# A change to a kernel

A Trainium2 kernel in raw Bass. Each change is traced through the code before it is run; then its result is given, and at the end why.

## The inputs

From the reference program:

~~~python
D_MODEL = 1024
BATCH = 1
SEQ = 256
DEPTH = 1
N_META = 16
D_SSD = D_MODEL
D_CONF = D_MODEL
D_MIX = D_SSD + D_CONF
SSD_HEADDIM = 64
SSD_HEADS = D_SSD // SSD_HEADDIM
SSD_GROUPS = 4
SSD_HPG = SSD_HEADS // SSD_GROUPS
SSD_STATE = 128
SSD_CONV = 4
SSD_CHUNK = 128
D_XBC = D_SSD + 2 * SSD_GROUPS * SSD_STATE
CONF_KERNEL = 31
D_IN = D_SSD + D_XBC + SSD_HEADS + 2 * D_CONF
PEER_HEADS = 8
PEER_NKEYS = 128
PEER_EXPERTS = PEER_NKEYS * PEER_NKEYS
PEER_DKEY = 256
PEER_TOPK = 16
PEER_BLOCK = 256
EPS = 1e-5
DEPTH_2 = 2
CHUNK = 64
Q_BLOCK = 128
N_MIXERS = 3
NEG_INF = -1e30
REL_BUCKETS = 32
REL_MAX_DIST = 128
REL_HEADS = 16
D_FF = 2816
A_HEADS = 8
A_HD = 64
A_VD = 2 * A_HD
B_HEADS = 16
B_Q_RANK = 256
B_KV_RANK = 256
B_VD = 64
IDX_HEADS = 8
IDX_DIM = 64
TOPK_MAX = 256
C_Q_HEADS = 16
C_KV_HEADS = 2
C_GROUP = C_Q_HEADS // C_KV_HEADS
C_HD = 64
WINDOW = 128
WINDOW_CHUNKS = -(-WINDOW // CHUNK)
C_BEHIND = WINDOW_CHUNKS * CHUNK
_drawn_inputs = setup_inputs
def setup_inputs(seed=0):
    out = dict(first_inputs(seed))
    for name, value in second_inputs(seed + 1).items():
        if name != "x":
            out[name + "_2"] = value
    return out
def setup_inputs(seed=0):
    import zlib
    import numpy as np
    out = dict(_drawn_inputs(seed))
    spreads = {}
    factors = {'ssd_D': 2.938, 'conf_ln_b': 2.92, 'b_q_norm_2': 8.0}
    for name, (base, spread) in spreads.items():
        noise = np.random.default_rng([zlib.crc32(name.encode()), seed]).standard_normal(out[name].shape)
        drawn = base * np.exp(spread * noise) if base else spread * noise
        out[name] = __import__('jax').numpy.asarray(drawn.astype(out[name].dtype))
    for name, factor in factors.items():
        out[name] = (out[name] * factor).astype(out[name].dtype)
    return out
~~~

## The kernel

This version passes the check below. Parts that the changes do not touch are left out, as marked.

~~~python
from contextlib import ExitStack
import numpy as np
import concourse.bass as bass
from concourse import mybir
F32 = mybir.dt.float32
F32R = mybir.dt.float32r
BF16 = mybir.dt.bfloat16
U32 = mybir.dt.uint32
ALU = mybir.AluOpType
ACT = mybir.ActivationFunctionType
AX = mybir.AxisListType.X
P = 128
D = 1024
KD = D // P
SEQ = 256
META = 16
T = META + SEQ
RING = 4
FF_CHUNKS = 2816 // P
# ... lines 20 to 26 left out
HEADS = 16
# ... lines 28 to 33 left out
TILE_1 = META + P
TILE_W = TILE_1 + T
REL = 528
UW = T + P
BUCKETS = 32
GATED_AT = HEADS * TILE_W + 4 * T + TILE_W + 3 * REL + HEADS * P + HEADS
PHASES = [
# ... lines 41 to 43 left out
    ("ffn1_in", 44, 8, 44, 4), ("ffn1_out", 24, 8, 8, 4),
# ... lines 45 to 51 left out
UNIT0, OUT0, UNITS, SPLIT0 = {}, {}, {}, {}
_u = _o = _v = 0
for _name, _units, _m, _outs, _nb in PHASES:
    UNIT0[_name], OUT0[_name], UNITS[_name], SPLIT0[_name] = _u, _o, _units, _v
    assert _u % RING == 0
# ... lines 57 to 75 left out
def shape_constants():
# ... lines 77 to 91 left out
    see = [np.where(chunk[None, :w] <= chunk[META + P * t:META + P * (t + 1), None], 0, NEG)
           for t, w in ((0, TILE_1), (1, T))]
    mask = np.concatenate(see, axis=1).astype(np.float32)
    rel = np.arange(REL) - (T - 1)
    n = np.abs(rel)
    half, exact = BUCKETS // 2, BUCKETS // 4
    large = exact + (np.log(np.maximum(n, 1).astype(np.float32) / np.float32(exact))
                     / np.float32(np.log(128 / exact)) * np.float32(half - exact)).astype(np.int32)
    bucket = np.where(rel > 0, half, 0) + np.where(n < exact, n, np.minimum(large, half - 1))
    onehot = (np.arange(BUCKETS)[:, None] == bucket[None, :]).astype(np.float32)
    return con, mask, onehot
def build(nc, a, out):
    h_spill = nc.dram_tensor("h_spill", (P, KD, SEQ), F32, kind="Internal").ap()
    bias_rows = nc.dram_tensor("bias_rows", (HEADS, P * REL), F32, kind="Internal").ap()
    with ExitStack() as ctx:
        def sb(name, shape, dt=F32):
            return ctx.enter_context(nc.sbuf_tensor(name, shape, dt))
        def sem(name):
            return ctx.enter_context(nc.semaphore(name))
# ... lines 111 to 133 left out
        ps = ctx.enter_context(nc.psum_tensor("ps", [P, 8, 512], F32))
# ... lines 135 to 140 left out
        class Carve:
            def __init__(self, base, size):
                self.base, self.at, self.size = base, 0, size
            def __call__(self, *shape):
                n = int(np.prod(shape))
                v = self.base[:, self.at:self.at + n]
                self.at += n
                assert self.at <= self.size, (self.at, self.size)
# ... lines 149 to 153 left out
        def bc(v, axis, n):
            shape = list(v.shape)
            shape.insert(axis, n)
            return v.unsqueeze(axis).broadcast_to(shape)
        def at(v, i):
# ... lines 159 to 164 left out
        acc_free = sem("acc_free")
# ... lines 166 to 177 left out
                count[0] += 1
                ins.then_inc(step, 1)
                if last or count[0] > 1:
                    eng.wait_ge(step, count[0] if last else count[0] - 1)
            return link, relay
# ... lines 183 to 188 stand in the diff
                    pass
        big = sb("big", [P, P * SEQ])
        m1 = Carve(big, P * SEQ)
        glu = m1(KD, CONF_TAPS - 1 + T)
        pair_at = m1.at
        pair_a, pair_g = m1(2, T), m1(2, T)
        state_at = m1.at
        raw = m1(4, SSD_TAPS - 1 + T)
        conv = m1(4, T)
        xbc = m1(16, T)
        z = m1(KD, SEQ)
        mix = m1(16, SEQ)
        y = mix[:, 0:KD, :]
        conf = mix[:, KD:2 * KD, :]
        hw_mix = m1(KD, T)
        w_dt = m1(KD, HEADS)
        dt_rows = m1(12, T)
        dt_tok = m1(3, 2 * HEADS)
        cum = m1(3, 3 * HEADS)
        dta_rows = m1(2, HEADS * P)
# ... lines 209 to 214 stand in the diff
        cs_c = m1(2, 512)
        m1.at = pair_at
# ... lines 217 to 222 stand in the diff
        q_t = m2(16, SEQ)
        keys_t = m2(16, KEYS)
        SAFE = m2.at // SEQ // RING
        scores = m2(2, HEADS, KEYS)
        rt = Carve(router, KD * T)
# ... lines 228 to 233 left out
        ht = Carve(hots, KD * T)
        hot_b, hot_a = ht(8, P), ht(8, P)
        zeros = ht(1, P)[:, 0, :]
        m3 = Carve(big, P * SEQ)
        bias = m3(HEADS, TILE_W)
# ... lines 239 to 249 stand in the diff
        p_t0, p_t1 = m3(2, T), m3(2, SEQ + P)
        o_a = m3(KD, T)
        small = m3(1, 80)
        m3.at = top
        lat = m3(4, T)
        k_idx = m3(1, T)
        w_idx = m3(1, SEQ)
        w_tok = m3(2, 8)
        q_idx = m3(4, SEQ)
        q_abs = m3(2 * HEADS, SEQ)
        soft_b = m3(2, TILE_W)
        pb_0, pb_1 = m3(2, SEQ), m3(2, SEQ + P)
        relu = m3(2, TILE_W)
        sel = m3(1, TILE_W)
        top8 = m3(1, 16)
        small_b = m3(1, 64)
        g_b = m3(1, 2)
        v_b = m3(3, D)
        o_b = m3(KD, SEQ)
        sel_bf = sb("sel_bf", [P, TILE_W], BF16)
# ... lines 270 to 284 left out
        keys_loaded, s_mm, s_done, xn_ready = [
            sem(n) for n in ("keys_loaded", "s_mm", "s_done", "xn_ready")]
        gate_in, gate_exp, route_done, route_turned = [
            sem(n) for n in ("gate_in", "gate_exp", "route_done", "route_turned")]
        gates_mm, gated_hid, y_acc = sem("gates_mm"), sem("gated_hid"), sem("y_acc")
# ... lines 290 to 297 stand in the diff
        lam_in, lam_mm, lam_exp = sem("lam_in"), sem("lam_mm"), sem("lam_exp")
        logits_mm, soft_in, soft_exp, p_ready, p_turned, p_copied, o_mm, o_copied = [
            sem(n) for n in ("logits_mm", "soft_in", "soft_exp", "p_ready", "p_turned", "p_copied", "o_mm", "o_copied")]
        o_sq, o_stat, o_std, o_ready = sem("o_sq"), sem("o_stat"), sem("o_std"), sem("o_ready")
# ... lines 302 to 307 left out
        b_logits, b_soft_in, b_exp, b_p_ready, b_turned, b_copied, b_o_mm, b_o_ready = [
            sem(n) for n in ("b_logits", "b_soft_in", "b_exp", "b_p_ready", "b_turned", "b_copied", "b_o_mm", "b_o_ready")]
        part_mm, score_step = sem("part_mm"), sem("score_step")
        hi_done = sem("hi_done")
# ... lines 312 to 318 stand in the diff
        def part_high(eng, name, it, c):
            u = UNIT0[name] + c
            eng.wait_ge(slot_loaded[u % RING], (it + (u // RING + 1)) * 16)
            nc.scalar.activation(w_hi[:, u % RING, :], ring[:, u % RING, :], ACT.Copy).then_inc(hi_done, 1)
        def part_low(eng, name, it, c):
            u, v = UNIT0[name] + c, SPLIT0[name] + c
# ... lines 325 to 327 left out
        def column(row, tok):
            if isinstance(tok, int):
                return slot_t[:, row, tok:tok + 1]
            return slot_t[:, row, bass.ds(tok, 1)]
        CHUNKS = [(0, META), (META, P), (META + P, P)]
        @block.sync
        def _(sp):
            def load_unit(name, i, s):
# ... lines 336 to 338 left out
                sp.dma_start(ring[:, s, 0:m * c], src.rearrange("p k c -> p (k c)")).then_inc(slot_loaded[s], 16)
            def stream(name, first=0, last=None):
                u0, n = UNIT0[name], UNITS[name]
                with sp.Fori(first, last or n // RING) as it:
                    for s in range(RING):
                        sp.wait_ge(unit_done, it * RING + (u0 + s - RING + 1))
                        load_unit(name, it * RING + s, s)
            sp.dma_start(h[:, :, META:T], a["x"]).then_inc(h_loaded, 16)
            sp.dma_start(h[:, :, 0:META], a["meta"]).then_inc(h_loaded, 16)
            sp.dma_start(vec[:, :], a["vec"]).then_inc(vec_loaded, 16)
# ... lines 349 to 354 stand in the diff
            for name in ("xbc", "z", "mix_out"):
                stream(name)
            sp.wait_ge(hw_ready, 8 * NORM["peer"] + 8)
            sp.dma_start(keys_t.rearrange("p k c -> p (k c)"), a["keys"]).then_inc(keys_loaded, 16)
            sp.wait_ge(acc_free, OUT0["mix_out"] + KD)
            sp.dma_start(h_spill, h[:, :, META:T]).then_inc(h_spilled, 16)
            stream("query")
            stream("down")
            stream("up", 0, 1)
            sp.wait_ge(route_turned, 1)
            sp.wait_ge(h_spilled, 16)
# ... lines 366 to 376 stand in the diff
            for i, (part, n) in enumerate([(p, k) for p, n in (("b_lat", 4), ("b_idx", 1), ("b_uq", 9), ("b_uv", 2))
                                           for k in range(n)]):
                u = UNIT0["b_in"] + i
                sp.wait_ge(unit_done, u - RING + 1)
                load_unit(part, n, u % RING)
            for name in ("b_out", "ffn4_in", "ffn4_out"):
                stream(name)
            sp.wait_ge(acc_free, OUT0["ffn4_out"] + KD)
            sp.dma_start(out, h[:, :, META:T]).then_inc(stored, 16)
            sp.wait_ge(stored, 16)
        @block.tensor
        def _(pe):
            def acc_bank(b, n):
                return ps[:, b, 0:n]
            def whole(u_it, s, bank_out, rhs, k0=0, start=True, stop=True):
                pe.wait_ge(slot_loaded[s], u_it * 16)
                for k in range(KD):
                    last = nc.tensor.matmul(bank_out, ring[:, s, k * P:(k + 1) * P], rhs(k0 + k),
                                            start=start and k == 0, stop=stop and k == KD - 1)
                last.then_inc(unit_done, 1)
            def split(units, b, bank_out, hi, lo, m=KD, k0=0, start=True, stop=True):
                pe.wait_ge(split_done, units)
                for k in range(m):
                    w = slice(k * P, (k + 1) * P)
                    nc.tensor.matmul(bank_out, w_hi[:, b, w], hi(k0 + k), start=start and k == 0, stop=False)
                    nc.tensor.matmul(bank_out, w_hi[:, b, w], lo(k0 + k), start=False, stop=False)
                    last = nc.tensor.matmul(bank_out, ring_lo[:, b, w], hi(k0 + k), start=False, stop=stop and k == m - 1)
                last.then_inc(unit_done, 1)
# ... lines 405 to 412 left out
            def bank_wait(name, i, banks):
                o = OUT0[name] + i
                if o >= 4:
                    pe.wait_ge(acc_free, o - banks + 1 if i >= banks else o - 3 if name in ("xbc", "z") else OUT0[name])
            def straight(name, i, parts, n, banks=4):
                bank_wait(name, i, banks)
                u = UNIT0[name] + i
                split(SPLIT0[name] + i + 1, u % RING, acc_bank(i % banks, n), *parts)
            def loop_8(name, parts, n):
                u0, o0 = SPLIT0[name], OUT0[name]
                pe.wait_ge(acc_free, o0)
                with pe.Fori(0, UNITS[name] // RING) as it:
                    for s in range(RING):
                        pe.wait_ge(acc_free, it * 4 + (o0 + s - 3))
                        split(it * 4 + (u0 + s + 1), s, acc_bank(s, n), *parts)
            def loop_3(name, parts, n):
                u0, o0 = SPLIT0[name], OUT0[name]
                pe.wait_ge(acc_free, o0)
                with pe.Fori(0, UNITS[name] // 12) as it:
                    for s in range(12):
                        if s % 3 == 0:
                            pe.wait_ge(acc_free, it * 4 + (o0 + s // 3 - 3))
                        split(it * 12 + (u0 + s + 1), s % RING, acc_bank(s // 3, n), *parts,
                              m=(KD, KD, FF_CHUNKS - 2 * KD)[s % 3], k0=KD * (s % 3), start=s % 3 == 0, stop=s % 3 == 2)
            def loop_pair(name, rhs, n):
                u0, o0 = UNIT0[name], OUT0[name]
                pe.wait_ge(acc_free, o0)
                with pe.Fori(0, UNITS[name] // RING) as it:
                    for s in range(RING):
                        if s % 2 == 0:
                            pe.wait_ge(acc_free, it * 2 + (o0 + s // 2 - 1))
# ... lines 444 to 449 stand in the diff
            for k in range(KD):
                last = nc.tensor.matmul(ps[0:HEADS, 5, 0:T], w_dt[:, k, :], hw_mix[:, k, :], start=k == 0, stop=k == KD - 1)
# ... lines 452 to 457 stand in the diff
                        last = nc.tensor.transpose(ps[0:n, 6, at0:at0 + HEADS], dt_rows[0:HEADS, row, t0:t0 + n],
                                                   ident[0:HEADS, 0:HEADS])
                last.then_inc(dt_turned, 1)
            def cumulate():
# ... lines 462 to 469 left out
            def turn_chunk(c):
                t0, n = CHUNKS[c]
                pe.wait_ge(xbc_ready, 16)
                for half in range(2):
                    if c >= 1:
                        pe.wait_ge(xdt_done, 2 * (c - 1) + half + 1)
                    for i in range(4):
                        last = nc.tensor.transpose(ps[0:n, 5 + half, i * P:(i + 1) * P], xbc[:, 4 * half + i, t0:t0 + n], ident)
# ... lines 478 to 577 left out
            for t in range(2):
                for b in range(4):
                    i = 4 * t + b
                    pe.wait_ge(acc_free, OUT0["query"] + (16 if t else 4 * b + 4))
# ... lines 582 to 609 left out
            pe.wait_ge(acc_free, OUT0["ffn1_in"])
            pe.wait_ge(gated_hid, SEQ // 4)
            for b in range(4):
                nc.tensor.matmul(ps[:, b, :], zeros, bc(zeros, 1, 4), start=True, stop=False, skip_group_check=True)
            with pe.Fori(0, UNITS["up"] // RING) as it:
                for s in range(RING):
                    b = s % PARTS
                    pe.wait_ge(split_done, it * 4 + (SPLIT0["up"] + s + 1))
# ... lines 618 to 620 left out
                        for weight, part in ((w_hi, b), (w_hi, 2 + b), (ring_lo, b)):
                            last = nc.tensor.matmul(ps[:, j // 2, (j % 2) * SEQ:(j % 2 + 1) * SEQ], weight[:, s, w],
                                                    hid_parts[:, part, :], start=False, stop=False, skip_group_check=True)
                    last.then_inc(unit_done, 1)
            for b in range(4):
# ... lines 626 to 640 stand in the diff
                pe.wait_ge(hw_ready, 8 * n)
# ... lines 642 to 657 stand in the diff
            for e in range(16):
                straight("a_in", e, normed(0), T)
            for i in range(16):
                pe.wait_ge(qk_sq, i + 1)
                if i >= 2:
# ... lines 663 to 669 left out
            for half in range(2):
                for c, (t0, n) in enumerate(CHUNKS):
                    i = 3 * half + c
                    pe.wait_ge(acc_free, OUT0["a_in"] + 16 + 4 * half + 4)
                    if i >= 2:
                        pe.wait_ge(v_copied, i - 1)
                    for j in range(4):
                        last = nc.tensor.transpose(ps[0:n, 5 + i % 2, j * P:(j + 1) * P], v_a[:, 4 * half + j, t0:t0 + n], ident)
                    last.then_inc(v_turned, 1)
            def a_logits(i):
# ... lines 680 to 682 left out
                if i == 0:
                    pe.wait_ge(qk_ready, 16)
                    pe.wait_ge(acc_free, OUT0["a_out"])
# ... lines 686 to 688 left out
                nc.tensor.matmul(ps[:, b, 0:TILE_1], q[:, META:TILE_1], k[:, 0:TILE_1], start=True, stop=True)
                nc.tensor.matmul(ps[:, b, TILE_1:TILE_W], q[:, TILE_1:T], k, start=True, stop=True)
                nc.tensor.matmul(ps[0:META, b, TILE_W:TILE_W + META], q[:, 0:META], k[:, 0:META],
                                 start=True, stop=True).then_inc(logits_mm, 1)
            def a_value(hd):
# ... lines 694 to 700 left out
                nc.tensor.transpose(ps[0:META, 4, 0:META], w[0:META, TILE_W:TILE_W + META], ident[0:META, 0:META])
                nc.tensor.transpose(ps[0:META, 4, META:TILE_1], w[:, 0:META], ident)
                nc.tensor.transpose(ps[0:META, 4, TILE_1:T], w[:, TILE_1:TILE_1 + META], ident).then_inc(p_turned, 1)
                nc.tensor.transpose(ps[:, 5, 0:P], w[:, META:TILE_1], ident)
                nc.tensor.transpose(ps[:, 5, P:2 * P], w[:, TILE_1 + META:TILE_1 + META + P], ident)
                nc.tensor.transpose(ps[:, 5, 2 * P:3 * P], w[:, TILE_1 + META + P:TILE_W], ident).then_inc(p_turned, 1)
# ... lines 707 to 716 left out
                nc.tensor.matmul(o[:, TILE_1:T], v_tok[:, 2, e], p_t1[:, hd % 2, SEQ:SEQ + P], start=False, stop=True).then_inc(o_mm, 1)
# ... lines 718 to 729 left out
            for e in range(KD):
                bank_wait("a_out", e, 4)
                u = UNIT0["a_out"] + e
                whole(u // RING + 1, u % RING, acc_bank(e % 4, T), lambda k: o_a[:, k, :])
            ffn(2, 0)
            ffn(3, 0)
# ... lines 736 to 739 left out
            u, o = UNIT0["b_in"] + 4, OUT0["b_in"] + 4
# ... lines 741 to 761 left out
            pe.wait_ge(acc_free, OUT0["b_in"] + 6)
# ... lines 763 to 766 left out
            def up_q(j):
                u = UNIT0["b_in"] + 5 + j
                pe.wait_ge(slot_loaded[u % RING], (u // RING + 1) * 16)
                for b in range(4):
                    o = OUT0["b_in"] + 6 + 4 * j + b
# ... lines 772 to 781 left out
            pe.wait_ge(acc_free, OUT0["b_in"] + 10)
            for i in range(8):
# ... lines 784 to 788 left out
                nc.tensor.matmul(ps[:, b, 0:TILE_1], q[:, 0:P], k[:, 0:TILE_1], start=True, stop=True)
                nc.tensor.matmul(ps[:, b, TILE_1:TILE_W], q[:, P:SEQ], k, start=True, stop=True).then_inc(idx_mm, 1)
# ... lines 791 to 808 left out
            for c, (t0, n) in enumerate(CHUNKS):
                for half in range(2):
                    o = OUT0["b_in"] + 42 + 2 * c + half
                    pe.wait_ge(acc_free, o - 3)
                    for k in range(2):
                        last = nc.tensor.matmul(ps[0:n, (2 + 2 * c + half) % 4, :], lat[:, 2 + k, t0:t0 + n],
                                                ring[:, (u + k) % RING, half * 512:(half + 1) * 512], start=k == 0, stop=k == 1)
                    if (c, half) == (2, 1):
# ... lines 817 to 819 left out
            def b_logit(hd):
                if hd == 0:
                    pe.wait_ge(sel_ready, 1)
                    pe.wait_ge(qa_ready, 2 * HEADS)
                    pe.wait_ge(acc_free, OUT0["b_out"])
# ... lines 825 to 827 left out
                for t, (c0, n) in enumerate(((0, TILE_1), (TILE_1, T))):
# ... lines 829 to 833 left out
            def b_value(hd):
# ... lines 835 to 837 left out
                else:
                    pe.wait_ge(acc_free, OUT0["b_out"])
# ... lines 840 to 842 left out
                nc.tensor.transpose(ps[0:META, 4, P:SEQ], w[:, TILE_1:TILE_1 + META], ident).then_inc(b_turned, 1)
                nc.tensor.transpose(ps[:, 5, 0:P], w[:, META:TILE_1], ident)
                nc.tensor.transpose(ps[:, 5, P:2 * P], w[:, TILE_1 + META:TILE_1 + META + P], ident)
                nc.tensor.transpose(ps[:, 5, 2 * P:3 * P], w[:, TILE_1 + META + P:TILE_W], ident).then_inc(b_turned, 1)
# ... lines 847 to 862 left out
            for e in range(KD):
                bank_wait("b_out", e, 4)
                u = UNIT0["b_out"] + e
                whole(u // RING + 1, u % RING, acc_bank(e % 4, SEQ), lambda k: o_b[:, k, :])
            ffn(4, META)
        @block.vector
        def _(dve):
# ... lines 870 to 889 left out
            def add_pair(name, base, c0):
                for j in range(KD):
                    dve.wait_ge(unit_done, UNIT0[name] + 2 * j + 2)
                    V_.tensor_tensor(h[:, j, c0:T], ps[:, j % 2, 0:T - c0], h[:, j, c0:T], ALU.add).then_inc(acc_free, 1)
                    dve.wait_ge(acc_free, OUT0[name] + j + 1)
                    gain(base, j, c0)
            def add_three(name, base, c0):
                for e in range(UNITS[name]):
# ... lines 898 to 902 left out
                    if base is not None or e + 2 < UNITS[name]:
                        low(name, e + 2)
                    if e % 3 == 2 and base is not None:
                        dve.wait_ge(acc_free, OUT0[name] + j + 1)
                        gain(base, j, c0)
            def add_single(name, base, c0):
                for j in range(KD):
                    V_.tensor_tensor(h[:, j, c0:T], result(name, j, T - c0), h[:, j, c0:T], ALU.add).then_inc(acc_free, 1)
                    dve.wait_ge(acc_free, OUT0[name] + j + 1)
# ... lines 912 to 961 left out
            def xbc_event(i):
                s = i % 4
                V_.tensor_tensor(raw[:, s, SSD_TAPS - 1:], result("xbc", i, T), rstd[:, :], ALU.mult).then_inc(acc_free, 1)
                dve.wait_ge(acc_free, OUT0["xbc"] + i + 1)
# ... lines 966 to 974 left out
            def copy_dt():
# ... lines 976 to 979 left out
                for c in range(2):
                    V_.tensor_copy(dta_rows[:, c, :].rearrange("p (h l) -> p h l", l=P),
                                   bc(dt_tok[:, 1 + c, HEADS:2 * HEADS], 2, P)).then_inc(dta_spread, 1)
# ... lines 983 to 987 left out
            def scale_x(c):
                n = CHUNKS[c][1]
                for half in range(2):
                    dve.wait_ge(turned, (3 * c if c < 2 else 6) + half + 1)
                    V_.tensor_tensor(xdt[0:n, c, half * 512:(half + 1) * 512].rearrange("p (h d) -> p h d", d=64),
                                     ps[0:n, 5 + half, :].rearrange("p (h d) -> p h d", d=64),
                                     bc(dt_tok[0:n, c, half * 8:half * 8 + 8], 2, 64), ALU.mult).then_inc(xdt_done, 1)
            def keep_state(c):
                dve.wait_ge(state_mm, c + 1)
                for half in range(2):
                    dst = state[:, c, half * 512:(half + 1) * 512]
                    if c == 0:
                        ins = V_.tensor_copy(dst, ps[:, 5 + half, :])
                    else:
                        link(V_.tensor_tensor(dst.rearrange("p (h d) -> p h d", d=64),
                                              state[:, 0, half * 512:(half + 1) * 512].rearrange("p (h d) -> p h d", d=64),
                                              bc(cum[:, 1, 2 * HEADS + 8 * half:2 * HEADS + 8 * half + 8], 2, 64), ALU.mult))
                        ins = V_.tensor_tensor(dst, dst, ps[:, 5 + half, :], ALU.add)
                ins.then_inc(state_done, 1)
                dve.wait_ge(state_done, c + 1)
            def decay_in(i):
# ... lines 1009 to 1013 left out
                link(V_.tensor_tensor(dst, ps[:, 5 + i % 2, :].rearrange("p (r l) -> p r l", l=P),
                                      bc(cum[:, c, 4 * g:4 * g + 4], 2, P), ALU.add))
                V_.tensor_tensor(dst, dst, bc(C("causal"), 1, 4), ALU.add).then_inc(dec_in, 1)
            def decay_out(i):
                dve.wait_ge(dec_done, i + 1)
                dst = dec_l[:, i % 2, :].rearrange("p (r l) -> p r l", l=P)
                V_.tensor_tensor(dst, dst, bc(ps[:, 2 + i % 2, 0:P], 1, 4), ALU.mult).then_inc(m_done, 1)
# ... lines 1021 to 1073 left out
            for half in range(2):
                dve.wait_ge(gstd_done, half + 1)
                for g in (2 * half, 2 * half + 1):
# ... lines 1077 to 1101 left out
            def lookup(dst, place, table, pick):
                step(V_.tensor_tensor(pick, bc(place, 2, TOPK), bc(C("iota", TOPK), 1, TOPK), ALU.is_equal))
                step(V_.tensor_tensor(pick, pick, bc(table, 1, TOPK), ALU.mult))
# ... lines 1105 to 1115 left out
            for t in range(2):
                dve.wait_ge(s_done, 4 * t + 4)
                for hd in range(PEER_HEADS):
                    for half in range(2):
                        top16(top_v[:, half, :], top_i[:, half, :], scores[:, t, 2 * hd + half, :])
                    step(V_.tensor_copy(top_f[:, :, :], top_i[:, :, :]))
                    step(V_.tensor_tensor(cand, bc(top_v[:, 0, :], 2, TOPK), bc(top_v[:, 1, :], 1, TOPK), ALU.add))
# ... lines 1123 to 1137 left out
            with dve.Fori(ahead[0] // RING, UNITS["down"] // RING) as it:
# ... lines 1139 to 1144 left out
            V_.tensor_tensor(g3, g3, bc(sums, 2, TOPK), ALU.mult).then_inc(route_done, 1)
            dve.wait_ge(route_turned, 1)
            flat = slot_t.rearrange("p a t -> p (a t)")
# ... lines 1148 to 1160 left out
            dve.wait_ge(acc_free, OUT0["up"])
# ... lines 1162 to 1170 left out
            def hidden_low(it, c):
                dve.wait_ge(hid_hi_done, it * 4 + (c + 1))
                b = c % PARTS
                V_.tensor_tensor(hid_parts[:, 2 + b, :], at(hid, it * 4 + c), hid_parts[:, b, :].bitcast(F32),
# ... lines 1175 to 1177 left out
            with dve.Fori(0, UNITS["up"] // RING - 1) as it:
# ... lines 1179 to 1181 left out
            for s in range(UNITS["up"] - RING, UNITS["up"]):
                low("up", s + 2)
                if s + 2 < UNITS["up"]:
# ... lines 1185 to 1187 left out
            for j in range(KD):
                V_.tensor_tensor(h[:, j, META:T], ps[:, j // 2, (j % 2) * SEQ:(j % 2 + 1) * SEQ], h[:, j, META:T],
                                 ALU.add).then_inc(h_ready, 1)
            invert("final", META)
            dve.wait_ge(meta_loaded, 16)
# ... lines 1193 to 1200 stand in the diff
            def ffn(f, c0, base):
                g0 = FF_CHUNKS * (f - 1)
                invert(f"ffn{f}", c0)
                name = f"ffn{f}_in"
                u0 = UNIT0[name]
                with dve.Fori(0, FF_CHUNKS // 2) as it:
                    for s in range(RING):
# ... lines 1208 to 1212 left out
                        if s % 2:
                            n = g0 + p + 1
                            dve.wait_ge(acc_free, it * 4 + (OUT0[name] + s + 1))
# ... lines 1216 to 1219 left out
                            hi = at(gated_hi, it * 2 + p)[:, c0:T]
                            V_.tensor_copy(hi, up_a[:, p, c0:T]).then_inc(gated_hi_done, 1)
                            dve.wait_ge(gated_hi_done, it * 2 + n)
                            V_.tensor_tensor(at(gated_lo, it * 2 + p)[:, c0:T], up_a[:, p, c0:T], hi.bitcast(F32),
                                             ALU.subtract).then_inc(gated_ready, 1)
                add_three(f"ffn{f}_out", base, c0)
            ffn(1, 0, VEC["ln_mix"])
# ... lines 1227 to 1240 left out
            for e in range(16):
# ... lines 1242 to 1244 left out
                if e == 0:
                    dve.wait_ge(acc_free, OUT0["a_in"] + 16)
                V_.scalar_tensor_tensor(x, x, g, o_a[:, e % 8, :], ALU.mult, ALU.mult).then_inc(qk_ready, 1)
            for e in range(16, 24):
                V_.tensor_tensor(v_a[:, e - 16, :], result("a_in", e, T), rstd[:, :], ALU.mult).then_inc(acc_free, 1)
                if e + 2 < UNITS["a_in"]:
# ... lines 1251 to 1254 left out
            dve.wait_ge(bias_ready, 1)
            RANGES = ((0, TILE_1, P), (TILE_1, TILE_W, P), (TILE_W, TILE_W + META, META))
            def stat_cols(hd, m):
                return 16 + 24 * (hd % 2) + 12 * m
            def soft_start(i):
# ... lines 1260 to 1265 left out
                for r, (a0, a1, rows) in enumerate(RANGES):
                    b0 = a0 if r < 2 else META
                    ins = V_.tensor_tensor_reduce(s[0:rows, a0:a1], ps[0:rows, i % 4, a0:a1],
                                                  bias[0:rows, 8 * m + hd, b0:b0 + a1 - a0], 1.0, TAKEN, ALU.add, ALU.max,
# ... lines 1270 to 1307 left out
            ffn(2, 0, VEC["ln_ffn1"] + KD)
            ffn(3, 0, VEC["ln_mix"] + KD)
            invert("b", 0)
            o0 = OUT0["b_in"]
# ... lines 1312 to 1341 left out
            TILES = ((0, TILE_1), (TILE_1, TILE_W))
# ... lines 1343 to 1367 left out
            for c, (t0, n) in enumerate(CHUNKS):
                for half in range(2):
                    i = 2 * c + half
# ... lines 1371 to 1374 left out
                    V_.tensor_copy(v_b[0:n, c, half * 512:(half + 1) * 512], ps[0:n, (2 + i) % 4, :]).then_inc(acc_free, 1)
            link(V_.tensor_tensor(sel[:, 0, :], sel[:, 0, :], mask[:, 0, :], ALU.add))
# ... lines 1377 to 1383 left out
            def b_start(hd):
# ... lines 1385 to 1388 left out
                for t, (a0, a1) in enumerate(TILES):
                    ins = V_.tensor_tensor_reduce(soft_b[:, hd % 2, a0:a1], ps[:, hd % 4, a0:a1], bias[:, hd, a0:a1],
# ... lines 1391 to 1414 left out
            ffn(4, META, None)
        @block.scalar
        def _(act):
# ... lines 1418 to 1422 left out
            def root(norm, c0, eps_value):
                n = NORM[norm]
                act.wait_ge(stat_ready, n + 1)
                A_(std[:, c0:T], ps[:, 4, c0:T], ACT.Sqrt, bias=eps[eps_value]).then_inc(std_ready, 1)
# ... lines 1427 to 1435 left out
            act.wait_ge(dt_exp, 1)
            A_(R(3), R(2), ACT.Exp, scale=-1.0).then_inc(dt_exp, 1)
            A_(dt_rows[0:HEADS, 9, 0:1], V("a_log", 0, HEADS), ACT.Exp).then_inc(dt_exp, 1)
            act.wait_ge(dt_u, 1)
# ... lines 1440 to 1445 stand in the diff
            def xbc_silu(i):
                act.wait_ge(xconv_ready, i + 1)
                A_(xbc[:, i, :], conv[:, i % 4, :], ACT.Silu).then_inc(xbc_ready, 1)
            for e in range(16):
# ... lines 1450 to 1465 left out
            def z_silu(e):
                act.wait_ge(acc_free, OUT0["z"] + e + 1)
# ... lines 1468 to 1474 left out
            for e in range(8):
# ... lines 1476 to 1478 left out
                if e < 2:
                    n = CHUNKS[e][1]
                    act.wait_ge(turned, 3 * e + 3)
                    A_(b_tok[0:n, e, :], ps[0:n, 7, :], ACT.Copy).then_inc(btok_done, 1)
# ... lines 1483 to 1493 left out
            A_(gate_std[:, 0:2, :].rearrange("p g t -> p (g t)"), ps[:, 5, :], ACT.Sqrt, bias=eps[EPS_1]).then_inc(gstd_done, 1)
            act.wait_ge(gstat, 4)
            A_(gate_std[:, 2:4, :].rearrange("p g t -> p (g t)"), ps[:, 6, :], ACT.Sqrt, bias=eps[EPS_1]).then_inc(gstd_done, 1)
            act.wait_ge(var_mm, 1)
            A_(std[:, 0:SEQ], ps[:, 2, 256:512], ACT.Sqrt, bias=eps[EPS_1]).then_inc(cstd_done, 1)
            for k in range(KD):
                act.wait_ge(ln_in, k + 1)
                A_(mix[:, KD + k, :], conf[:, k, :], ACT.Silu, bias=V("ln_b", k), scale=V("ln_g", k)).then_inc(mix_ready, 1)
            high("query", 0)
            high("query", 1)
            squares("peer", META, acc_free, OUT0["mix_out"])
            root("peer", META, EPS_1)
            for e in range(16):
                high("query", e + 2)
            for i in range(8):
                t, b = i // 4, i % 4
                act.wait_ge(s_mm, i + 1)
                A_(scores[:, t, 4 * b:4 * b + 4, :].rearrange("p j k -> p (j k)"), ps[:, 5 + i % 2, :], ACT.Copy).then_inc(s_done, 1)
            def hidden(first, last):
                with act.Fori(first, last) as it:
                    for s in range(RING):
                        high("down", s + 2, it)
                        act.wait_ge(unit_done, it * RING + (UNIT0["down"] + s + 1))
                        A_(at(hid, it * RING + s), ps[:, s, 0:SEQ], ACT.Gelu).then_inc(acc_free, 1)
# ... lines 1518 to 1523 left out
            def hidden_high(it, c):
                if not (isinstance(it, int) and it * 4 + c < PARTS):
                    act.wait_ge(unit_done, it * 4 + (UNIT0["up"] + c - 1))
                A_(hid_parts[:, c % PARTS, :], at(hid, it * 4 + c), ACT.Copy).then_inc(hid_hi_done, 1)
            def hots_act(n, b, first):
# ... lines 1529 to 1534 left out
                A_(rows, rows, ACT.Relu, bias=C("ones", 1), scale=-1.0).then_inc(hot_act, 1)
# ... lines 1536 to 1544 left out
            with act.Fori(0, UNITS["up"] // RING - 1) as it:
                for s in range(RING):
                    high("up", s + 2, it)
                    hidden_high(it, s + 2)
            for s in range(UNITS["up"] - RING, UNITS["up"]):
                high("up", s + 2)
                if s + 2 < UNITS["up"]:
                    hidden_high(0, s + 2)
# ... lines 1553 to 1572 stand in the diff
                with act.Fori(0, FF_CHUNKS // 2) as it:
                    for s in range(RING):
                        high(f"ffn{f}_in", s + 2, it)
                        if s % 2 == 0:
                            p = s // 2
                            act.wait_ge(acc_free, it * 4 + (o0 + 2 * p + 1))
                            A_(up_a[:, p, c0:T], up_a[:, p, c0:T], ACT.Silu).then_inc(silu_ready, 1)
                name = f"ffn{f}_out"
                for e in range(UNITS[name]):
                    if f < 4 or e + 2 < UNITS[name]:
                        high(name, e + 2)
                    if e % 3 == 2 and f < 4:
# ... lines 1585 to 1594 stand in the diff
                high("a_in", e + 2)
                act.wait_ge(acc_free, OUT0["a_in"] + e + 1)
                A_(sq[:, e, :], q_a[:, e, :], ACT.Square).then_inc(qk_sq, 1)
            for e in range(8, 16):
                high("a_in", e + 2)
            for i in range(8, 24):
                if i >= 8:
# ... lines 1602 to 1604 left out
                    A_(o_a[:, i % 8, :], ps[:, 5 + i % 2, 0:T], ACT.Sqrt, bias=eps[EPS_2]).then_inc(qk_std, 1)
                if i < 16:
                    act.wait_ge(acc_free, OUT0["a_in"] + i + 1)
# ... lines 1608 to 1612 left out
            for half in range(2):
                for c, (t0, n) in enumerate(CHUNKS):
                    i = 3 * half + c
                    act.wait_ge(v_turned, i + 1)
                    A_(v_tok[0:n, c, half * 512:(half + 1) * 512], ps[0:n, 5 + i % 2, :], ACT.Copy).then_inc(v_copied, 1)
            def a_exp(i):
# ... lines 1619 to 1622 left out
                for r, (a0, a1, rows) in enumerate(((0, TILE_1, P), (TILE_1, TILE_W, P), (TILE_W, TILE_W + META, META))):
                    ins = A_(s[0:rows, a0:a1], s[0:rows, a0:a1], ACT.Exp, bias=small[0:rows, 0, c + 3 + r:c + 4 + r],
                             accum_out=small[0:rows, 0, c + 6 + r:c + 7 + r])
                ins.then_inc(soft_exp, 1)
            def a_copy(hd):
                act.wait_ge(p_turned, 2 * hd + 1)
                A_(p_t0[0:META, hd % 2, :], ps[0:META, 4, 0:T], ACT.Copy).then_inc(p_copied, 1)
                act.wait_ge(p_turned, 2 * hd + 2)
                A_(p_t1[:, hd % 2, :], ps[:, 5, 0:SEQ + P], ACT.Copy).then_inc(p_copied, 1)
# ... lines 1632 to 1640 left out
            for i in range(KD):
                act.wait_ge(o_stat, i + 1)
                A_(q_a[:, i, :], ps[:, 4, 0:T], ACT.Sqrt, bias=eps[EPS_2]).then_inc(o_std, 1)
            high("ffn2_in", 0)
            high("ffn2_in", 1)
            squares("ffn2", 0, acc_free, OUT0["a_out"])
            ffn(2, 0)
            ffn(3, 0)
            root("b", 0, EPS_2)
            for e in range(5):
                if e + 2 < IN_PARTS["b_in"]:
                    high("b_in", e + 2)
                act.wait_ge(acc_free, OUT0["b_in"] + e + 1)
                A_(sq[:, e, :], lat[:, e, :] if e < 4 else k_idx[:, 0, :], ACT.Square).then_inc(lat_sq, 1)
            for i, dst in enumerate((relu[:, 0, 0:T], relu[:, 1, 0:T], sel[:, 0, 0:T])):
                act.wait_ge(lat_stat, i + 1)
                A_(dst, ps[:, 4, 0:T], ACT.Sqrt, bias=eps[EPS_2]).then_inc(lat_std, 1)
            for i in range(8):
# ... lines 1659 to 1661 left out
                A_(relu[:, i % 2, :], ps[:, 6 + i % 2, 0:TILE_W], ACT.Relu, scale=0.125).then_inc(relu_done, 1)
            def head_std(hd):
# ... lines 1664 to 1666 left out
                A_(soft_b[:, hd % 2, 0:SEQ], ps[:, 4, 0:SEQ], ACT.Sqrt, bias=eps[EPS_2]).then_inc(qa_std, 1)
            for j in range(1, 10):
                if j < 9:
                    for b in range(4):
                        act.wait_ge(acc_free, OUT0["b_in"] + 6 + 4 * j + b + 1)
# ... lines 1672 to 1678 left out
            def b_exps(hd):
                act.wait_ge(b_soft_in, hd + 1)
                c = 8 * (hd % 2)
                for t, (a0, a1) in enumerate(((0, TILE_1), (TILE_1, TILE_W))):
                    s = soft_b[:, hd % 2, a0:a1]
                    ins = A_(s, s, ACT.Exp, bias=small_b[:, 0, c + 2 + t:c + 3 + t], accum_out=small_b[:, 0, c + 4 + t:c + 5 + t])
                ins.then_inc(b_exp, 1)
            def b_copy(hd):
                act.wait_ge(b_turned, 2 * hd + 1)
                A_(pb_0[0:META, hd % 2, :], ps[0:META, 4, 0:SEQ], ACT.Copy).then_inc(b_copied, 1)
                act.wait_ge(b_turned, 2 * hd + 2)
                A_(pb_1[:, hd % 2, :], ps[:, 5, 0:SEQ + P], ACT.Copy).then_inc(b_copied, 1)
# ... lines 1691 to 1697 left out
            squares("ffn4", META, acc_free, OUT0["b_out"])
            ffn(4, META)
        @block.gpsimd
        def _(pool):
# ... lines 1702 to 1705 left out
            for e in range(UNITS["conf"] + UNITS["xbc"] + 3):
                part_low(nc.gpsimd, "conf", 0, e)
            for c in range(2):
# ... lines 1709 to 1713 left out
                nc.gpsimd.tensor_tensor(xdtd[0:n, c, :].rearrange("p (h d) -> p h d", d=64),
                                        xdt[0:n, c, :].rearrange("p (h d) -> p h d", d=64),
                                        bc(cum[0:n, c, HEADS:2 * HEADS], 2, 64), ALU.mult).then_inc(xdtd_done, 1)
            for e in range(4, 8):
                part_low(nc.gpsimd, "z", 0, e)
            for i in range(8):
# ... lines 1720 to 1724 left out
                nc.gpsimd.tensor_tensor(cs_c[:, i % 2, :].rearrange("p (r l) -> p r l", l=P),
                                        ecs[:, i % 2, :].rearrange("p (r l) -> p r l", l=P),
                                        bc(xbc[:, 12 + g, t0:t0 + P], 1, 4), ALU.mult).then_inc(cs_done, 1)
            def distances(n, tok, b, first):
                if not first:
                    pool.wait_ge(hot_abs, n - 1)
                keys = slot_t[:, 0, tok:tok + 4] if isinstance(tok, int) else slot_t[:, 0, bass.ds(tok, 4)]
                nc.gpsimd.tensor_tensor(diff[:, b, :, :], bc(C("iota"), 1, 4), bc(keys, 2, P),
                                        ALU.subtract).then_inc(hot_diff, 1)
            pool.wait_ge(slots_ready, 1)
            distances(0, 0, 0, True)
            distances(1, 4, 1, True)
# ... lines 1737 to 1742 stand in the diff
    k, n = w.shape
    return w.reshape(k // P, P, n // P, P).transpose(2, 1, 0, 3)
def two_units(w):
    k, n = w.shape
    return w.reshape(2, k // P // 2, P, n // P, P).transpose(3, 0, 2, 1, 4).reshape(2 * n // P, P, k // P // 2, P)
# ... lines 1748 to 1753 left out
def layout(i):
# ... lines 1755 to 1771 left out
    for n, wi, wo in ((1, "ffn1", 0), (2, "ffn2", 0), (3, "ffn1", 1), (4, "ffn2", 1)):
        c = cols(f[f"{wi}_wi_2"][wo])
        a[f"ffn{n}_in"] = np.stack([c[:FF_CHUNKS], c[FF_CHUNKS:]], 1).reshape(2 * FF_CHUNKS, P, KD, P)
        a[f"ffn{n}_out"] = three_units(f[f"{wi}_wo_2"][wo])
# ... lines 1776 to 1785 left out
    a["rel"] = f["rel_bias_2"]
# ... lines 1787 to 1796 left out
    a["con"], a["mask"], a["onehot"] = shape_constants()
# ... lines 1798 to 1810 left out
~~~

## The check

Each version is built for the chip and then run in the instruction-level simulator with its race detector on. The run must end, and the outputs must be finite and agree with the reference within bounds. A version can fail by a data race, a semaphore race, a deadlock, NaN or inf, wrong values, a read of memory that it has not written, or a refusal by the build. The simulator fills memory that was never written with NaN and refuses most reads of bytes that still belong to an earlier tile.

## Change 1, to the kernel above

~~~diff
--- before.py
+++ after.py
@@ -183,6 +183,8 @@
         NORM = {n: i for i, n in enumerate(["mix", "peer", "final", "ffn1", "a", "ffn2", "ffn3", "b", "ffn4"])}
         w_heads = sb("w_heads", [P, KD, 8])
         slot_t = sb("slot_t", [P, 3, SEQ])
+        onehot = slot_t[0:BUCKETS, :, :].rearrange("p a t -> p (a t)")[:, 0:REL]
+        rel_w = slot_t[0:BUCKETS, :, :].rearrange("p a t -> p (a t)")[:, REL:REL + HEADS]
         with nc.sbuf_tensor("before", [P, GATED_AT], F32):
             with nc.sbuf_tensor("gated_hi", [P, FF_CHUNKS, T], F32R) as gated_hi:
                 with nc.sbuf_tensor("gated_lo", [P, FF_CHUNKS, T], F32R) as gated_lo:
@@ -209,6 +211,7 @@
         xdt = m1(3, D)
         b_tok = m1(2, GROUPS * P)
         ecs, dec_l = m1(2, 512), m1(2, 512)
+        m1_end = m1.at
         m1.at = state_at
         state = m1(2, D)
         m1.at = pair_at
@@ -217,6 +220,8 @@
         gate_std = m1(GROUPS, SEQ)
         gate_rstd = gate_std
         xdtd = Carve(sq[:, :, :].rearrange("p k t -> p (k t)"), KD * T)(2, D)
+        u_rows = big[0:HEADS, P * SEQ - REL:P * SEQ]
+        assert m1_end <= P * SEQ - REL
         hid = big[:, :].rearrange("p (i t) -> p i t", t=SEQ)
         m2 = Carve(big, P * SEQ)
         m2.at = P * SEQ - HEADS * (SEQ + KEYS + 2 * KEYS)
@@ -239,11 +244,6 @@
         up_a, up_b = m3(2, T), m3(2, T)
         mask = m3(1, TILE_W)
         top = m3.at
-        u_rows = m3(2, REL)
-        onehot = m3(1, REL)
-        bias_cols = m3(HEADS, P)
-        rel_w = m3(1, HEADS)
-        m3.at = top
         q_a, k_a, v_a = m3(KD, T), m3(KD, T), m3(KD, T)
         v_tok = m3(3, D)
         soft = m3(4, TILE_W + META)
@@ -290,8 +290,8 @@
         slots_ready = sem("slots_ready")
         hot_dve, hot_act, hot_diff, hot_abs = [sem(n) for n in ("hot_dve", "hot_act", "hot_diff", "hot_abs")]
         meta_loaded = sem("meta_loaded")
-        rel_loaded, cols_ready, u_mm, u_copied, bias_loaded, bias_ready = [
-            sem(n) for n in ("rel_loaded", "cols_ready", "u_mm", "u_copied", "bias_loaded", "bias_ready")]
+        rel_loaded, u_mm, u_copied, u_spread, mask_loaded, bias_loaded, bias_ready = [
+            sem(n) for n in ("rel_loaded", "u_mm", "u_copied", "u_spread", "mask_loaded", "bias_loaded", "bias_ready")]
         silu_ready, gated_ready = sem("silu_ready"), sem("gated_ready")
         qk_sq, qk_stat, qk_std, qk_ready, v_turned, v_copied = [
             sem(n) for n in ("qk_sq", "qk_stat", "qk_std", "qk_ready", "v_turned", "v_copied")]
@@ -312,7 +312,6 @@
         split_done = sem("split_done")
         hid_hi_done, hid_split, h_spilled, h_back, xn_raw, gated_raw, gated_hi_done, hwf_ready = [
             sem(n) for n in ("hid_hi_done", "hid_split", "h_spilled", "h_back", "xn_raw", "gated_raw", "gated_hi_done", "hwf_ready")]
-        u_stored = [sem("u_stored_0"), sem("u_stored_1")]
         def hid_sq(k):
             return glu[:, k, 0:SEQ]
         block = ctx.enter_context(nc.Block())
@@ -349,6 +348,8 @@
             sp.dma_start(con[:, :], a["con"]).then_inc(con_loaded, 16)
             sp.dma_start(w_heads[:, :, :].rearrange("p k c -> p (k c)"), a["w_heads"]).then_inc(con_loaded, 16)
             sp.dma_start(w_dt.rearrange("p k c -> p (k c)"), a["w_dt"]).then_inc(wdt_loaded, 16)
+            sp.dma_start(onehot, a["onehot"]).then_inc(rel_loaded, 16)
+            sp.dma_start(rel_w, a["rel"]).then_inc(rel_loaded, 16)
             for s in range(RING):
                 load_unit("conf", s, s)
             stream("conf", 1)
@@ -366,11 +367,14 @@
             sp.dma_start(h[:, :, META:T], h_spill).then_inc(h_back, 16)
             sp.dma_start(h[:, :, 0:META], a["meta_2"]).then_inc(meta_loaded, 16)
             stream("up", 1)
+            stream("ffn1_in", 0, 1)
             sp.wait_ge(y_acc, 1)
-            sp.dma_start(mask[:, 0, :], a["mask"]).then_inc(rel_loaded, 16)
-            sp.dma_start(onehot[0:BUCKETS, 0, :], a["onehot"]).then_inc(rel_loaded, 16)
-            sp.dma_start(rel_w[0:BUCKETS, 0, :], a["rel"]).then_inc(rel_loaded, 16)
-            stream("ffn1_in")
+            sp.dma_start(mask[:, 0, :], a["mask"]).then_inc(mask_loaded, 16)
+            sp.wait_ge(u_spread, 16)
+            skewed = bias_rows[:, P - 1:P - 1 + P * (REL - 1)].rearrange("h (q r) -> q h r", r=REL - 1)
+            sp.dma_start(bias[:, :, 0:TILE_1], skewed[:, :, P:P + TILE_1]).then_inc(bias_loaded, 16)
+            sp.dma_start(bias[:, :, TILE_1:TILE_W], skewed[:, :, 0:T]).then_inc(bias_loaded, 16)
+            stream("ffn1_in", 1)
             stream("ffn1_out")
             for name in ("a_in", "a_out", "ffn2_in", "ffn2_out", "ffn3_in", "ffn3_out"):
                 stream(name)
@@ -444,6 +448,11 @@
                         whole(it + (u0 // RING + 1), s, acc_bank(s // 2, n), rhs, k0=KD * (s % 2),
                               start=s % 2 == 0, stop=s % 2 == 1)
             pe.wait_ge(con_loaded, 32)
+            pe.wait_ge(rel_loaded, 32)
+            for half in range(2):
+                last = nc.tensor.matmul(ps[0:HEADS, 6 + half, 0:REL // 2], rel_w, onehot[:, half * (REL // 2):(half + 1) * (REL // 2)],
+                                        start=True, stop=True)
+            last.then_inc(u_mm, 1)
             stats("mix", 0)
             pe.wait_ge(hwf_ready, 8)
             pe.wait_ge(wdt_loaded, 16)
@@ -452,6 +461,7 @@
             last.then_inc(dt_mm, 1)
             def turn_dt():
                 pe.wait_ge(dt_done, 1)
+                pe.wait_ge(u_copied, 2)
                 for c, (t0, n) in enumerate(CHUNKS):
                     for i, row in enumerate((10, 11)):
                         at0 = (2 * c + i) * HEADS
@@ -626,15 +636,6 @@
                 last = nc.tensor.matmul(ps[:, b, :], zeros, bc(zeros, 1, 4), start=False, stop=True, skip_group_check=True)
             last.then_inc(y_acc, 1)
             stats("final", META)
-            def bias_row(hd):
-                pe.wait_ge(cols_ready, 1)
-                for half in range(2):
-                    if hd >= 1:
-                        pe.wait_ge(u_copied, hd)
-                    last = nc.tensor.matmul(ps[:, 5 + half, 0:REL // 2], bias_cols[0:BUCKETS, hd, :],
-                                            onehot[0:BUCKETS, 0, half * (REL // 2):(half + 1) * (REL // 2)],
-                                            start=True, stop=True)
-                last.then_inc(u_mm, 1)
             def ffn(f, c0):
                 n = NORM[f"ffn{f}"]
                 stats(f"ffn{f}", c0)
@@ -642,16 +643,7 @@
                 loop_8(f"ffn{f}_in", normed(c0), T - c0)
                 pe.wait_ge(gated_ready, FF_CHUNKS * f)
                 gated = (lambda k: gated_hi[:, k, c0:T], lambda k: gated_lo[:, k, c0:T])
-                if f > 1:
-                    loop_3(f"ffn{f}_out", gated, T - c0)
-                    return
-                for e in range(UNITS["ffn1_out"]):
-                    if e % 3 == 0:
-                        pe.wait_ge(acc_free, OUT0["ffn1_out"] + max(e // 3 - 3, 0))
-                    split(SPLIT0["ffn1_out"] + e + 1, e % RING, acc_bank(e // 3 % 4, T), *gated,
-                          m=(KD, KD, FF_CHUNKS - 2 * KD)[e % 3], k0=KD * (e % 3), start=e % 3 == 0, stop=e % 3 == 2)
-                    if e < HEADS:
-                        bias_row(e)
+                loop_3(f"ffn{f}_out", gated, T - c0)
             ffn(1, 0)
             stats("a", 0)
             pe.wait_ge(hw_ready, 8 * NORM["a"])
@@ -1193,8 +1185,6 @@
             for j in range(KD):
                 V_.scalar_tensor_tensor(h[:, j, META:T], h[:, j, META:T], V("norm_final", j), rstd[:, META:T],
                                         ALU.mult, ALU.mult).then_inc(h_ready, 1)
-            dve.wait_ge(rel_loaded, 48)
-            V_.tensor_copy(bias_cols[0:BUCKETS, :, :], bc(rel_w[0:BUCKETS, 0, :], 2, P)).then_inc(cols_ready, 1)
             dve.wait_ge(h_ready, 16)
             for k in range(KD):
                 gain(VEC["ln_ffn1"], k, 0)
@@ -1440,6 +1430,11 @@
             A_(R(7), R(4), ACT.Ln).then_inc(dt_log, 1)
             high("conf", 0)
             high("conf", 1)
+            act.wait_ge(u_mm, 1)
+            for half in range(2):
+                A_(u_rows[:, half * (REL // 2):(half + 1) * (REL // 2)], ps[0:HEADS, 6 + half, 0:REL // 2], ACT.Copy).then_inc(u_copied, 1)
+            act.wait_ge(u_copied, 2)
+            act.dma_start(bias_rows.rearrange("h (q r) -> h q r", r=REL), bc(u_rows, 1, P)).then_inc(u_spread, 16)
             def conf_sigmoid(j):
                 act.wait_ge(acc_free, OUT0["conf"] + 2 * j + 2)
                 A_(pair_g[:, j % 2, :], pair_g[:, j % 2, :], ACT.Sigmoid).then_inc(sig_ready, 1)
@@ -1553,20 +1548,6 @@
             squares("final", META, h_ready, 0)
             root("final", META, EPS_1)
             squares("ffn1", 0, h_ready, 8)
-            def store_bias_row(hd):
-                act.wait_ge(u_mm, hd + 1)
-                if hd >= 2:
-                    act.wait_ge(u_stored[hd % 2], 16 * (hd // 2))
-                A_(u_rows[:, hd % 2, 0:REL // 2], ps[:, 5, 0:REL // 2], ACT.Copy)
-                A_(u_rows[:, hd % 2, REL // 2:REL], ps[:, 6, 0:REL // 2], ACT.Copy).then_inc(u_copied, 1)
-                act.wait_ge(u_copied, hd + 1)
-                act.dma_start(bias_rows[hd].rearrange("(q r) -> q r", r=REL), u_rows[:, hd % 2, :]).then_inc(u_stored[hd % 2], 16)
-            def load_bias():
-                act.wait_ge(u_stored[0], 16 * HEADS // 2)
-                act.wait_ge(u_stored[1], 16 * HEADS // 2)
-                skewed = bias_rows[:, P - 1:P - 1 + P * (REL - 1)].rearrange("h (q r) -> q h r", r=REL - 1)
-                act.dma_start(bias[:, :, 0:TILE_1], skewed[:, :, P:P + TILE_1]).then_inc(bias_loaded, 16)
-                act.dma_start(bias[:, :, TILE_1:TILE_W], skewed[:, :, 0:T]).then_inc(bias_loaded, 16)
             def ffn(f, c0):
                 root(f"ffn{f}", c0, EPS_2)
                 o0 = OUT0[f"ffn{f}_in"]
@@ -1585,10 +1566,6 @@
                         j = e // 3
                         act.wait_ge(acc_free, OUT0[name] + j + 1)
                         A_(sq[:, j, 0:T], h[:, j, 0:T], ACT.Square).then_inc(sq_ready, 1)
-                    if f == 1 and 1 <= e <= HEADS:
-                        store_bias_row(e - 1)
-                    if f == 1 and e == HEADS + 3:
-                        load_bias()
             ffn(1, 0)
             root("a", 0, EPS_2)
             for e in range(8):
@@ -1737,6 +1714,7 @@
             with pool.Fori(1, SEQ // 8) as it:
                 distances(it * 2, it * 8, 0, False)
                 distances(it * 2 + 1, it * 8 + 4, 1, False)
+            pool.wait_ge(mask_loaded, 16)
             pool.wait_ge(bias_loaded, 32)
             nc.gpsimd.tensor_tensor(bias[:, :, :], bias[:, :, :], bc(mask[:, 0, :], 1, HEADS), ALU.add).then_inc(bias_ready, 1)
 def column_blocks(w):
~~~

### Trace

1. Hunks in order.
 - `onehot` and `rel_w` become views of `slot_t` on partitions 0 to 31, columns 0 to 527 and 528 to 543.
 - `m1_end` records the end of the first carve of `big`. `u_rows` becomes `big[0:HEADS, P * SEQ - REL:P * SEQ]`, guarded by an assert. The m3 copies of `u_rows`, `onehot`, `bias_cols` and `rel_w` go.
 - Semaphores `cols_ready` and the two `u_stored` go. `u_spread` and `mask_loaded` come.
 - SP loads onehot and rel at the start. After `y_acc` it loads the mask, waits for `u_spread`, and loads both bias ranges. `ffn1_in` is streamed in two parts.
 - PE gets two matmuls into banks 6 and 7 at the start, and `turn_dt` waits `u_copied` 2. `bias_row` and the special ffn1 loop go.
 - DVE loses the `bias_cols` copy.
 - ACT gets two early copies and a spreading DMA. `store_bias_row` and `load_bias` go.
 - Pool waits `mask_loaded` before `bias_loaded`.

2. Does the assert hold? T = 272.
 - `glu` 8 x 302 = 2416. The pairs add 1088, giving 3504. `raw` 4 x 275 = 1100 gives 4604, and `conv` 1088 gives 5692.
 - `xbc` 4352 gives 10044, `z` 2048 gives 12092, `mix` 4096 gives 16188, `hw_mix` 2176 gives 18364, `w_dt` 128 gives 18492.
 - `dt_rows` 3264 gives 21756, `dt_tok` 96 gives 21852, `cum` 144 gives 21996, `dta_rows` 4096 gives 26092.
 - `xdt` 3072 gives 29164, `b_tok` 1024 gives 30188, `ecs` and `dec_l` 2048 give 32236.
 - The limit is 32768 - 528 = 32240. It holds by 4 floats, so no mixer buffer touches `u_rows`.

3. Are the matmul operands legal and written? `slot_t` has 768 columns and 544 are used. `rel_w` is [32, 16], the rhs is [32, 264], and the output is [16, 264], inside one 2 KiB bank. `pe.wait_ge(rel_loaded, 32)` covers exactly the two loads into that memory; the mask no longer shares the semaphore. Both halves are separate single-matmul groups with start and stop in their own banks. The second matmul signals `u_mm`, and matmuls complete in order, so both banks are covered.

4. When is `slot_t` reused? Its routing contents are needed at `route_turned`, long after the early PE reads. The PE must have passed those two matmuls to do any of the mixer, query or score work that routing waits on, for instance `dve.wait_ge(s_done, 4 * t + 4)`, which descends from `s_mm`. That chain closes the reuse.

5. Banks 6 and 7: ACT reads after `act.wait_ge(u_mm, 1)`. The next printed PE write to bank 6 is in `turn_dt`, which waits `u_copied` 2, the total of the two copies. Bank 7 is read later as `ps[0:n, 7, :]`, written after `turn_dt` as far as the printed order shows. The stats result is in bank 4 and the dt product in bank 5. Some early users are left out.

6. Can the early waits lock? PE reaches `u_mm` from loads alone. ACT's copies come after its dt logs, which need PE's dt product, and that product precedes `turn_dt`. PE then waits for ACT, which waits only for a past `u_mm`. No cycle.

7. The spreading DMA: `act.wait_ge(u_copied, 2)` precedes it, so it reads both halves finished. Source `bc(u_rows, 1, P)` is [16, 128, 528], a repeated source, which the Trainium skill's DMA page permits; the destination names each element once. The slowest dims are both 16. For head h the contents are 128 copies of the row, as the old per-head store gave from 128 equal partitions. Values agree.

8. Reading back: SP waits `u_spread` 16 before the skewed loads. The view ends at 127 + 128 x 527 = 67583, within 67584. `bias` occupies floats 0 to 6655 of `big` and `mask` 7744 to 8159, both former `hid` space, so both need the up phase to be done. `sp.wait_ge(y_acc, 1)` stands before them, and `y_acc` follows all the up matmuls.

9. SP streaming: `stream("ffn1_in", 0, 1)` runs one trip and `stream("ffn1_in", 1)` the other ten. It waits only on up units, which are already loaded, so `y_acc` stays reachable. Pool waits 16 and 32, matching one mask DMA and two bias DMAs.

10. Who overwrites `u_rows` after the DMA has been issued? The second carve starts at 32768 - 16 x 640 = 22528. `q_t` takes it to 26624, `keys_t` to 28672, and `scores` (2 x 16 x 128 = 4096) to 32768. So `scores` covers 32240 to 32767 on all partitions, 0 to 15 included.
 - The first writer is ACT: `A_(scores[:, t, 4 * b:4 * b + 4, :]..., ps[:, 5 + i % 2, :], ACT.Copy)`. For i = 6 it writes 31744 to 32255, overlapping the first 16 floats of `u_rows`. For i = 7 it writes 32256 to 32767, wholly inside `u_rows`.

11. Is the DMA's read finished by then? ACT issued it, but issue order is not completion. The Trainium skill's DMA page says the completion semaphore is the ordering a kernel author has. The score copy waits `s_mm` i + 1, a PE count that follows query and key data and none of which descends from `u_spread`. The sole wait on `u_spread` anywhere in the diff is SP's, after `y_acc`. The name is new, so no unchanged left-out line can wait on it. SP's mix, query and down streams all precede that wait, so nothing SP signals earlier carries it either.
 - The final `hid` units (125 to 127, floats 32000 to 32767) are a further ACT write of the same bytes, also before `y_acc`.

12. Could elapsed time excuse it? The DMA moves 16 x 128 x 528 x 4 bytes, about 4.3 MB, probably finished well before the scores. The numbers would then come out right. An ordering-based detector still finds a DMA read and an ACT write of the same SBUF bytes with no edge between them. The removed code did hold such an edge: `act.wait_ge(u_stored[...])` before reuse and in `load_bias`.

13. Weighing: arithmetic, space, banks and counts close in the printed lines. The unclosed place is the DMA read of `u_rows` against ACT's score copies i = 6 and 7. It is present on every schedule as a missing edge and is met before any later stage. The forecast is a data race report, with doubt only over whether the detector goes by ordering or by overlap in time.

Verdict before the run: it fails with a data race (chance of passing: 19 in 100).

### Result

The version failed with a data race.

~~~text
RaceCondition: Single-core race (core 0)
WRITE(big) without proper synchronization with prior op READ(big) that updates u_spread to 16, but this WRITE only waited on u_spread >= 0. The prior op is SDMA packets on HWDGE queue of Activation (qActDynamicHW) engines 0,1,2,3,4,5,6,7,8,9,10,11,12,13,14,15 (#0 on engine 0).
Prior Instruction I-11101 : ACT DMACopy wait:S[u_copied]>=2 out=[dt.float32@bias_rows_set:[[528, 2048], [1, 1], [1, 528]]] in=[dt.float32@big_set+32240:[[32768, 16], [0, 128], [1, 528]]] queue=qActDynamicHW mode=Copy oob_is_err=True cce_op=AluOpType.bypass single_packet=False ant_dge_precooked=False  update:S[u_spread]+=16
Current Instruction I-11400 : ACT Activation wait:S[s_mm]>=7 out=[dt.float32@big_set+31744:[[32768, 128], [1, 512]]] in=[dt.float32@ps_set+2560:[[4096, 128], [1, 512]], 0, 1, 0] func=ActivationFunctionType.Copy  update:S[s_done]++1
~~~

## Trying a fix

Steps 10 and 11 hold. The read is the spreading DMA of `u_rows` at float 32240 of `big`. The write at 31744, 512 floats long and behind `s_mm` 7, is the score copy for i = 6. ACT never waits for `u_spread` 16; it must before these copies, which also covers i = 7 and the last `hid` units.

~~~diff
--- before.py
+++ after.py
@@ -1501,4 +1501,5 @@
             for e in range(16):
                 high("query", e + 2)
+            act.wait_ge(u_spread, 16)
             for i in range(8):
                 t, b = i // 4, i % 4
~~~

The full count of 16 shows that every engine of the spreading DMA has finished, so ACT's score copies and its later `hid` writes follow the read. The DMA depends only on earlier ACT copies, so the wait cannot lock, and no count or space total changes. What remains is a fault the first one hid, most likely around the earlier bias load into `big`, where some readers of `hid` stand in left-out lines; the printed `y_acc` wait appears to order them. Chance of passing: 87 in 100.

The patched version passed the check.

The run confirms that the one added wait ends the reported race and brings no deadlock; the patched version was not run on a chip. It cures the fault and keeps the whole change. It gives up any overlap of the spreading DMA with the score copies, including i = 0 to 5, which do not touch `u_rows`; the wait could stand just before i = 6. The printed code shows no other place to mend.

## Why change 1 failed

The deciding rule is on the Trainium skill's DMA page: issuing a DMA does not order its completion, and only the full semaphore increment does. Before the change `u_rows` sat in the m3 carve, used after the up phase, and `act.wait_ge(u_stored[hd % 2], ...)` guarded its reuse. On a chip nothing would hold the write back. The DMA is issued much earlier, so real damage is possible but likely rare; not run.

The trace in hindsight. Steps 10 and 11 decided it, with the carve sum and the missing wait on `u_spread`.

Step 7 is false in "The slowest dims are both 16": the message shows the destination carried as `[528, 2048]`, so its slowest dim is 2048; the source's is 16. All 16 engines still serve the DMA.

The result settles the doubt that step 13 left: the detector goes by ordering. The patched version, which differs from the failing one by one wait, also passes in the simulator with the early matmuls, the `slot_t` reuse, banks 6 and 7, and the split `ffn1_in` stream as the change left them. Step 5 rested partly on left-out bank users.

To carry over. When a DMA's source buffer moves into memory that a later phase carves up again, add up the carve offsets and find a wait for that DMA's full count before the first overlapping write by a compute engine. The wait may stand in the writer's own stream or in an engine whose later signal the writer waits for; that the writer is the engine that issued the DMA does not replace it.
